# A change to a kernel

A Trainium2 kernel in raw Bass. Each change is traced through the code before it is run; then its result is given, and at the end why.

## The inputs

From the reference program:

~~~python
D_MODEL = 1024
BATCH = 1
SEQ = 512
DEPTH = 1
CHUNK = 64
N_MEM = 256
EPS = 1e-6
A_HEADS = 16
A_KV_HEADS = 2
A_HEAD_DIM = 64
A_GROUP = A_HEADS // A_KV_HEADS
WINDOW = 128
WIN_CHUNKS = WINDOW // CHUNK
KEY_SPAN = WIN_CHUNKS * CHUNK
REL_BUCKETS = 32
REL_MAX_DIST = WINDOW
X_HEADS = 4
X_HEAD_DIM = 128
POOL_WINDOWS = (2, 4, 8, 16)
POOL_GROUPS = len(POOL_WINDOWS)
POOL_GROUP_DIM = 128
POOL_WIDTH = POOL_GROUPS * POOL_GROUP_DIM
N_BRANCH = 3
D_FF = -(-8 * D_MODEL // 768) * 256
A_Q = A_HEADS * A_HEAD_DIM
A_KV = A_KV_HEADS * A_HEAD_DIM
X_Q = X_HEADS * X_HEAD_DIM
IN_COLS = A_Q + 2 * A_KV + X_Q + POOL_WIDTH + N_BRANCH * D_MODEL
kernel_name = "hybrid_swa_sink_pool_memxattn_block"
_drawn_inputs = setup_inputs
def setup_inputs(seed: int = 0) -> dict:
    key = jax.random.key(seed)
    ks = jax.random.split(key, 24)
    f32 = jnp.float32
    def nrm(k, shape, fan_in):
        return jax.random.normal(k, shape, f32) * (fan_in ** -0.5)
    def gain(k, shape):
        return jnp.ones(shape, f32) + 0.02 * jax.random.normal(k, shape, f32)
    L = DEPTH
    return {
        "x": jax.random.normal(ks[0], (BATCH, SEQ, D_MODEL), f32),
        "mem": jax.random.normal(ks[1], (BATCH, N_MEM, D_MODEL), f32),
        "norm_mix_pre": gain(ks[2], (L, D_MODEL)),
        "norm_mix_post": gain(ks[3], (L, D_MODEL)),
        "norm_mem": gain(ks[4], (L, D_MODEL)),
        "w_in": nrm(ks[5], (L, D_MODEL, IN_COLS), D_MODEL),
        "rel_bias": 0.1 * jax.random.normal(ks[6], (REL_BUCKETS, A_HEADS), f32),
        "attn_sinks": 0.5 * jax.random.normal(ks[7], (L, A_HEADS), f32),
        "w_mem_kv": nrm(ks[8], (L, D_MODEL, 2 * X_Q), D_MODEL),
        "w_pool_map": nrm(ks[9], (L, POOL_GROUPS, POOL_GROUP_DIM, POOL_GROUP_DIM), POOL_GROUP_DIM),
        "pool_scale": gain(ks[10], (L, POOL_WIDTH)),
        "w_branch_a": nrm(ks[11], (L, A_Q, D_MODEL), A_Q),
        "w_branch_x": nrm(ks[12], (L, X_Q, D_MODEL), X_Q),
        "w_branch_p": nrm(ks[13], (L, POOL_WIDTH, D_MODEL), POOL_WIDTH),
        "w_out": nrm(ks[14], (L, D_MODEL, D_MODEL), D_MODEL),
        "norm_ffn_pre": gain(ks[15], (L, D_MODEL)),
        "norm_ffn_post": gain(ks[16], (L, D_MODEL)),
        "w_ffn_gate": nrm(ks[17], (L, D_MODEL, D_FF), D_MODEL),
        "w_ffn_up": nrm(ks[18], (L, D_MODEL, D_FF), D_MODEL),
        "w_ffn_down": nrm(ks[19], (L, D_FF, D_MODEL), D_FF),
    }
def setup_inputs(seed=0):
    import zlib
    import numpy as np
    out = dict(_drawn_inputs(seed))
    spreads = {}
    factors = {'norm_mix_pre': 3.073,
     'norm_mix_post': 3.653,
     'norm_mem': 8.0,
     'rel_bias': 14.997,
     'attn_sinks': 64.0,
     'pool_scale': 9.841,
     'norm_ffn_pre': 3.447,
     'norm_ffn_post': 51.976}
    for name, (base, spread) in spreads.items():
        noise = np.random.default_rng([zlib.crc32(name.encode()), seed]).standard_normal(out[name].shape)
        drawn = base * np.exp(spread * noise) if base else spread * noise
        out[name] = __import__('jax').numpy.asarray(drawn.astype(out[name].dtype))
    for name, factor in factors.items():
        out[name] = (out[name] * factor).astype(out[name].dtype)
    return out
~~~

## The kernel

This version passes the check below. Parts that the changes do not touch are left out, as marked.

~~~python
import math
from contextlib import ExitStack
import numpy as np
import concourse.bass as bass
from concourse import mybir
F32 = mybir.dt.float32
F32R = mybir.dt.float32r
BF16 = mybir.dt.bfloat16
ALU = mybir.AluOpType
ACT = mybir.ActivationFunctionType
AX_X = mybir.AxisListType.X
P = 128
SEQ, D, N_MEM = 512, 1024, 256
TT, MT, KT = SEQ // P, N_MEM // P, D // P
CHUNK = 64
NC_ = SEQ // CHUNK
A_HEADS, HD, GROUPS = 16, 64, 2
KEYS = 2 * CHUNK
X_HEADS = 4
POOL_WINDOWS = (2, 4, 8, 16)
PAD = 16
D_FF = 2816
FT = D_FF // P
EPS = 1e-6
A_SCALE = float(HD) ** -0.5
X_SCALE = float(P) ** -0.5
REL_BUCKETS = 32
K_COL = A_HEADS * HD
V_COL = K_COL + P
QX_COL = V_COL + P
PIN_COL = QX_COL + X_HEADS * P
GATE_COL = PIN_COL + 4 * P
A_UNITS = GROUPS * NC_
X_UNITS = X_HEADS * 2
UNITS = A_UNITS + X_UNITS
KB = 1024
PAIR_OF = (2, 0, 1, 3)
WARM_UP = (30, 0, 0, 16)
EARLY = 3
X_AFTER = (2, 3, 5, 6)
TAIL = 8
def bucket_ranges():
    rel = np.arange(-(KEYS - 1), CHUNK)[::-1]
    nb, n = REL_BUCKETS // 2, np.abs(rel)
    exact = nb // 2
    large = exact + (np.log(np.maximum(n, 1) / exact) / np.log(KEYS / exact) * (nb - exact)).astype(np.int32)
    ids = (rel > 0) * nb + np.where(n < exact, n, np.minimum(large, nb - 1))
    cuts = [0] + [i for i in range(1, len(ids)) if ids[i] != ids[i - 1]] + [len(ids)]
    return [(a, b, int(ids[a])) for a, b in zip(cuts, cuts[1:])]
def plan():
    steps = [[("mem", h)] for h in range(2 * X_HEADS)]
    steps += [[("k", 0)], [("v", 0)]]
    steps += [[("q", j)] for j in range(8)]
    steps += [[("qx", h)] for h in range(X_HEADS)]
    steps += [[("pin", g)] for g in range(4)]
    def gates(jp):
        return [[("gate", 6 * jp + 2 * b + i)] for b in range(3) for i in range(2)]
    def merge(jp):
        a = [[("a", 2 * jp)], [("a", 2 * jp + 1)]]
        return a + [[("p", j), ("x", j)] for j in (2 * jp, 2 * jp + 1)]
    steps += gates(0) + gates(1)
    steps += merge(0) + gates(2) + merge(1) + gates(3) + merge(2) + merge(3)
    first = steps.index([("pin", 0)])
    for g in range(4):
        steps[first + 3 + 2 * g].append(("map", g))
    n = len(steps)
    stream = [("step", s) for s in range(n)]
    for c, at in ((1, n - 2), (0, n - 6)):
        stream[at:at] = [("out", 2 * c), ("out", 2 * c + 1)]
    stream += [("out", k) for k in range(4, KT)]
    stream += [("ffn", e) for e in range(2 * FT)]
    stream += [("down", k) for k in range(FT)]
    return steps, stream
def encoder_block(nc, x, mem, g_mix_pre, g_mix_post, g_mem, w_in, rel_bias, sinks, w_mem_kv, w_pool_map,
                  pool_scale, w_branch_a, w_branch_x, w_branch_p, w_out, g_ffn_pre, g_ffn_post,
                  w_gate, w_up, w_down, out):
    steps, stream = plan()
    NS = len(steps)
    tiles = [t for s in steps for t in s]
    tile_no = {t: n for n, t in enumerate(tiles)}
    step_end = np.cumsum([len(s) for s in steps]).tolist()
    at_stream = {g: n for n, g in enumerate(stream)}
    UNIT0 = steps.index([("q", 5)])
    copied_kinds = ("mem", "k", "v", "q", "qx", "pin", "gate")
    copied_no, merged_no = {}, {}
    for t in tiles:
        d = copied_no if t[0] in copied_kinds else merged_no
        d[t] = len(d) + 1
    def ap(t, offset, pattern):
        return bass.AP(t.tensor, t.offset + offset, pattern)
    def row_bcast(v, n=D):
        return ap(v, 0, [[0, P], [1, n]])
    BASE = 16512
    def sb(name, kb, shape, dt=F32):
        return nc.alloc_sbuf_tensor_at(name, shape, dt, offset=BASE + int(kb * KB))
    raw = [sb(f"raw{i}", 8 * i, [P, 2, 1024]) for i in range(2)]
    narrow_at = [16, 24, 32, 196]
    w_hi = [sb(f"w_hi{i}", a, [P, 8, P], F32R) for i, a in enumerate(narrow_at)]
    w_lo = [sb(f"w_lo{i}", a + 4, [P, 8, P], F32R) for i, a in enumerate(narrow_at)]
    hT_hi, hT_lo = sb("hT_hi", 40, [P, KT, SEQ], F32R), sb("hT_lo", 56, [P, KT, SEQ], F32R)
    memT_hi, memT_lo = sb("memT_hi", 72, [P, KT, N_MEM], F32R), sb("memT_lo", 80, [P, KT, N_MEM], F32R)
    gates = sb("gates", 72, [P, 12, SEQ])
    k_dup = sb("k_dup", 96, [P, GROUPS, CHUNK + SEQ])
    v_c = sb("v_c", 100.5, [P, NC_, P])
    bias = sb("bias", 104.5, [P, GROUPS, 4, KEYS])
    mv = sb("mv", 108.5, [P, MT, X_HEADS, P])
    probs = [sb(f"probs{i}", 112.5 + 2 * i, [P, 4, P]) for i in range(2)]
    probsT = sb("probsT", 116.5, [P, 4, P])
    pooled = [sb(f"pooled{i}", 118.5 + 2.0625 * i, [P, PAD + SEQ]) for i in range(4)]
    vT = sb("vT", 118.5, [P, CHUNK + SEQ])
    mrg_hi, mrg_lo = sb("mrg_hi", 96, [P, KT, SEQ], F32R), sb("mrg_lo", 112, [P, KT, SEQ], F32R)
    oa_hi, oa_lo = sb("oa_hi", 128, [P, 8, SEQ], F32R), sb("oa_lo", 144, [P, 8, SEQ], F32R)
    x_in = sb("x_in", 128, [P, TT, D])
    mem_in = sb("mem_in", 144, [P, MT, D])
    square0 = sb("square0", 152, [P, D])
    g_mem_b = sb("g_mem_b", 156, [P, D])
    q = sb("q", 160, [P, 4, NC_, 2, CHUNK])
    g_mix_pre_b = sb("g_mix_pre_b", 172, [P, D])
    ox_hi, ox_lo = sb("ox_hi", 160, [P, 4, SEQ], F32R), sb("ox_lo", 168, [P, 4, SEQ], F32R)
    op_hi, op_lo = sb("op_hi", 176, [P, 4, SEQ], F32R), sb("op_lo", 184, [P, 4, SEQ], F32R)
    mvT = sb("mvT", 176, [P, X_HEADS, N_MEM])
    rel_row = sb("rel_row", 180, [A_HEADS, 192])
    bias_back = sb("bias_back", 184, [P, GROUPS, 4, KEYS])
    relT = sb("relT", 181, [A_HEADS, REL_BUCKETS])
    qx = sb("qx", 192, [P, X_HEADS, SEQ])
    mk = sb("mk", 200, [P, X_HEADS, N_MEM])
    mixed = [sb(f"mixed{i}", 192 + 2 * i, [P, SEQ]) for i in range(2)]
    part = sb("part", 200, [P, SEQ])
    out_at = [40, 48, 56, 64, 72, 80, 88, 196]
    wo_hi = [sb(f"wo_hi{k}", a, [P, D], F32R) for k, a in enumerate(out_at)]
    wo_lo = [sb(f"wo_lo{k}", a + 4, [P, D], F32R) for k, a in enumerate(out_at)]
    x1 = sb("x1", 128, [P, TT, D])
    g_post_b = sb("g_post_b", 144, [P, D])
    h2T_hi, h2T_lo = sb("h2T_hi", 148, [P, KT, SEQ], F32R), sb("h2T_lo", 164, [P, KT, SEQ], F32R)
    y = [sb(f"y{i}", 180 + 4 * i, [P, D]) for i in range(2)]
    g_ffn_pre_b = sb("g_ffn_pre_b", 188, [P, D])
    f_hi, f_lo = sb("f_hi", 40, [P, FT, SEQ], F32R), sb("f_lo", 84, [P, FT, SEQ], F32R)
    silu = [sb(f"silu{i}", 180 + 2 * i, [P, SEQ]) for i in range(2)]
    prod = [sb(f"prod{i}", 184 + 2 * i, [P, SEQ]) for i in range(2)]
    down_at = [188, 16, 24, 32, 196, 148, 156, 164, 172]
    ND = len(down_at)
    wd_hi = [sb(f"wd_hi{k}", a, [P, D], F32R) for k, a in enumerate(down_at)]
    wd_lo = [sb(f"wd_lo{k}", a + 4, [P, D], F32R) for k, a in enumerate(down_at)]
    w_map = sb("w_map", 204, [P, 4, P])
    square1 = sb("square1", 204, [P, D], BF16)
    ident = sb("ident", 206, [P, P])
    small_at = [206.5]
    def small(name, shape):
        t = sb(name, small_at[0], shape)
        small_at[0] += 32 * math.ceil(4 * int(np.prod(shape[1:])) / 32) / KB
        return t
    sink = small("sink", [P, GROUPS, 4])
    scale_p = small("scale_p", [P, 4])
    inv_count = small("inv_count", [P, PAD])
    minus_half, warm = small("minus_half", [P, 1]), small("warm", [P, 1])
    part_meansq = small("part_meansq", [P, 26])
    meansq = small("meansq", [P, 20])
    rstd = small("rstd", [P, 20])
    row_max = [small(f"row_max{i}", [P, 4]) for i in range(2)]
    neg_max = [small(f"neg_max{i}", [P, 4]) for i in range(2)]
    sink_gap = [small(f"sink_gap{i}", [P, 4]) for i in range(2)]
    row_sum = [small(f"row_sum{i}", [P, 4]) for i in range(2)]
    denom = [small(f"denom{i}", [P, 4]) for i in range(2)]
    inv_denom = [small(f"inv_denom{i}", [P, 4]) for i in range(2)]
    assert small_at[0] <= 207.8
    rel_dram = nc.dram_tensor("rel_scratch", [A_HEADS, 192], F32, kind="Internal").ap()
    NORM_MEM, NORM_X, NORM_MIX, NORM_POST = 0, MT, MT + TT, MT + 3 * TT
    norm_parts = [1] * NORM_MIX + [2, 1] * TT + [2] * TT
    norm_part = [sum(norm_parts[:n]) for n in range(len(norm_parts))]
    with ExitStack() as ctx:
        pair = [ctx.enter_context(nc.psum_tensor(f"pair{i}", [P, 2, SEQ], F32)) for i in range(4)]
        def bk(i):
            return pair[i // 2][:, i % 2, :]
        def row_banks(t):
            return pair[PAIR_OF[t]][:, :, :].rearrange("p a b -> p (a b)")
        def row_bank(t, h):
            return bk(2 * PAIR_OF[t] + h)
        scores = pair[2]
        def sem(name):
            return ctx.enter_context(nc.semaphore(name))
        raw_in = [sem(f"raw_in{i}") for i in range(2)]
        mem_loaded = [sem(f"mem_loaded{i}") for i in range(MT)]
        x_loaded = [sem(f"x_loaded{i}") for i in range(TT)]
        x_again = [sem(f"x_again{i}") for i in range(TT)]
        gain_loaded = {n: sem(f"gain_{n}") for n in ("mem", "pre", "post", "ffn_pre", "ffn_post")}
        rel_loaded, rel_built, rel_saved, bias_loaded = (sem(n) for n in ("rel_loaded", "rel_built", "rel_saved", "bias_loaded"))
        smalls_loaded = sem("smalls_loaded")
        consts_ready, pads_ready, warmed = sem("consts_ready"), sem("pads_ready"), sem("warmed")
        pool_chain, vec_chain = sem("pool_chain"), sem("vec_chain")
        weights_hi, weights_split = sem("weights_hi"), sem("weights_split")
        squares_summed, rstd_ready = sem("squares_summed"), sem("rstd_ready")
        rows_normed, rows_turned, turned_hi, turned_split = (sem(n) for n in ("rows_normed", "rows_turned", "turned_hi", "turned_split"))
        tile_full, tile_copied, tile_merged = sem("tile_full"), sem("tile_copied"), sem("tile_merged")
        scores_full, scores_read, neg_max_ready, exps_done = (sem(n) for n in ("scores_full", "scores_read", "neg_max_ready", "exps_done"))
# ... lines 195 to 198 left out
        out_full, rows_gained, x1_ready = sem("out_full"), sem("rows_gained"), sem("x1_ready")
        ffn_full, silu_ready, prod_ready, f_hi_done, f_split = (sem(n) for n in ("ffn_full", "silu_ready", "prod_ready", "f_hi_done", "f_split"))
        down_used, down_full, result_ready, stored = (sem(n) for n in ("down_used", "down_full", "result_ready", "stored"))
        w_in_v = w_in.rearrange("(k p) n -> p k n", p=P)
# ... lines 203 to 205 left out
        wp_v, wx_v = (w.rearrange("(k p) n -> p k n", p=P) for w in (w_branch_p, w_branch_x))
        def chunk_halves(first):
            kind, n = first
            if kind in ("out", "down"):
                w = w_out if kind == "out" else w_down
                return [w[P * (n + i):P * (n + i + 1), :] for i in range(2)]
            if kind == "ffn":
                v, col = (gate_v, up_v)[(n // 2) % 2], 2 * P * (n // 4)
            else:
                t, i = steps[n][0]
                if t == "p":
# ... lines 217 to 221 left out
                elif t == "gate":
                    v, col = w_in_v, GATE_COL + D * (i % 6 // 2) + 2 * P * (i // 6)
                else:
                    v, col = w_in_v, {"k": K_COL, "q": 0, "qx": QX_COL, "pin": PIN_COL}[t] + P * i
            return [v[:, 4 * h:4 * h + 4, col:col + 2 * P] for h in range(2)]
        def raw_view(s):
            r = raw[s // 2 % 2]
            if stream[s][0] in ("out", "down"):
                return r[:, s % 2, :]
            return r[:, :, :].rearrange("p a (k c) -> p (a k) c", c=2 * P)[:, :, P * (s % 2):P * (s % 2) + P]
        def split_at(s):
            kind, n = stream[s]
            if kind == "step":
                return w_hi[n % 3][:, :, :], w_lo[n % 3][:, :, :]
            if kind == "ffn":
                return w_hi[n % 4][:, :, :], w_lo[n % 4][:, :, :]
            if kind == "out":
                return wo_hi[n][:, :], wo_lo[n][:, :]
            return wd_hi[n % ND][:, :], wd_lo[n % ND][:, :]
        def wait_split_free(eng, s):
# ... lines 242 to 246 left out
            elif kind == "out":
                eng.wait_ge(tile_full, len(tiles))
                eng.wait_ge(mrg_split, KT)
            elif kind == "ffn" and n < 3:
                eng.wait_ge(tile_full, len(tiles))
            elif kind == "ffn" and n == 3:
                eng.wait_ge(out_full, TT)
            elif kind == "ffn":
                eng.wait_ge(ffn_full, n - 3)
            elif kind == "down" and n == 0:
                eng.wait_ge(rows_turned, E_V + 2 * TT)
            elif kind == "down" and n < 4:
                eng.wait_ge(ffn_full, 2 * FT - 4 + n)
            elif kind == "down" and n < ND:
                eng.wait_ge(ffn_full, 2 * FT)
            elif kind == "down":
                eng.wait_ge(down_used, n - ND + 1)
        def split_hi(eng, s):
            if s % 2 == 0:
                eng.wait_ge(raw_in[s // 2 % 2], 32 * (s // 4 + 1))
            wait_split_free(eng, s)
            eng.activation(split_at(s)[0], raw_view(s), ACT.Copy).then_inc(weights_hi, 1)
        def split_lo(eng, s):
            eng.wait_ge(weights_hi, s + 1)
            hi, lo = split_at(s)
            eng.tensor_tensor(lo, raw_view(s), hi.bitcast(F32), ALU.subtract).then_inc(weights_split, 1)
        def stream_upto(step):
            return at_stream[("step", min(step + 2, NS - 1))] + 1
        def unit_of(u):
            if u < A_UNITS:
                return "a", u // NC_, u % NC_
            return "x", (u - A_UNITS) // 2, (u - A_UNITS) % 2
        def o_at(u, hi):
            kind, a, b = unit_of(u)
            if kind == "a":
                return (oa_hi if hi else oa_lo)[:, 4 * a:4 * a + 4, CHUNK * b:CHUNK * b + CHUNK]
            return (ox_hi if hi else ox_lo)[:, a, 2 * P * b:2 * P * b + 2 * P]
        def o_psum(u):
            v = bk(7)[:, 0:2 * P]
            return v.rearrange("p (j q) -> p j q", j=4) if u < A_UNITS else v
        def turned_at(e, hi):
            t, h = (e // 2, e % 2) if e < 2 * MT else (e // 2 - MT, e % 2)
            dst = ((memT_hi, memT_lo) if e < 2 * MT else (hT_hi, hT_lo))[0 if hi else 1]
            return dst[:, 4 * h:4 * h + 4, P * t:P * t + P]
        def as4(v):
            return v.rearrange("p (j q) -> p j q", j=4)
        E_MEM, E_X = 2 * MT, 2 * MT + 2 * TT
        E_MV, E_V = E_X + 2, E_X + 4
        FFN0 = at_stream[("ffn", 0)]
        RAW_FFN = [32 * ((FFN0 + 4 + 2 * h) // 4 + 1) for h in range(2)]
        def ffn_raw(i):
            return raw_view(FFN0 + i)
        block = ctx.enter_context(nc.Block())
        @block.sync
        def _(sp):
            chunks = len(stream) // 2
            def load_chunk(c):
                if c >= 2:
                    sp.wait_ge(weights_split, 2 * c - 2)
                for h, src in enumerate(chunk_halves(stream[2 * c])):
                    dst = raw[c % 2][:, h, :]
                    if len(src.shape) == 3:
                        dst = dst.rearrange("p (k n) -> p k n", k=4)
                    sp.dma_start(dst, src).then_inc(raw_in[c % 2], 16)
# ... lines 311 to 327 left out
            for i in range(4 * GROUPS):
# ... lines 329 to 333 left out
                for half in range(2):
                    head = 8 * g + 4 * (pr % 2) + pr // 2 + 2 * half
                    sp.dma_start(bias_back[64 * half:64 * half + 64, g, pr, :],
                                 ap(rel_dram, 192 * head, [[1, CHUNK], [1, KEYS]])).then_inc(bias_loaded, 16)
            last_out = at_stream[("out", KT - 1)] // 2
            for c in range(9, last_out + 1):
                load_chunk(c)
# ... lines 341 to 344 left out
            sp.dma_start(g_ffn_pre_b[:, :], row_bcast(g_ffn_pre)).then_inc(gain_loaded["ffn_pre"], 16)
            for c in range(FFN0 // 2, FFN0 // 2 + 2):
                load_chunk(c)
            with sp.Fori(1, FT // 2) as f:
                for j, v in enumerate((gate_v, up_v)):
                    c = FFN0 // 2 + j
                    sp.wait_ge(weights_split, 2 * c - 2 + 4 * f)
                    for h in range(2):
                        sp.dma_start(raw[c % 2][:, h, :].rearrange("p (k n) -> p k n", k=4),
                                     v[:, 4 * h:4 * h + 4, bass.ds(2 * P * f, 2 * P)]).then_inc(raw_in[c % 2], 16)
            sp.wait_ge(x1_ready, TT)
            sp.dma_start(g_post_b[:, :], row_bcast(g_ffn_post)).then_inc(gain_loaded["ffn_post"], 16)
            for c in range(at_stream[("down", 0)] // 2, chunks):
                load_chunk(c)
            for t in range(TT):
# ... lines 360 to 365 left out
        def _(pool):
# ... lines 367 to 377 left out
            def link(ins):
                chain[0] += 1
                ins.then_inc(pool_chain, 1)
                pool.wait_ge(pool_chain, chain[0])
            def inverse_rms(n):
                c = norm_part[n]
                pool.wait_ge(squares_summed, c + 1)
                link(pool.tensor_scalar(meansq[:, n:n + 1], part_meansq[:, c:c + 1], 1.0, EPS, ALU.mult, ALU.add))
                if norm_parts[n] == 2:
                    pool.wait_ge(squares_summed, c + 2)
                    link(pool.tensor_tensor(meansq[:, n:n + 1], meansq[:, n:n + 1], part_meansq[:, c + 1:c + 2], ALU.add))
                pool.tensor_tensor(rstd[:, n:n + 1], meansq[:, n:n + 1], minus_half[:, :], ALU.pow)\
                    .then_inc(rstd_ready, 1)
            for n in range(MT + TT):
                inverse_rms(n)
            pool.wait_ge(rows_turned, E_V)
            for i in range(4):
                pool.memset(pooled[i][:, 0:PAD], 0.0).then_inc(pads_ready, 1)
            pool.wait_ge(pads_ready, 6)
            for g, w in enumerate(POOL_WINDOWS):
# ... lines 398 to 402 left out
                while d < w:
                    nxt = pooled[2 + n % 2]
                    link(pool.tensor_tensor(nxt[:, PAD:], cur[:, PAD:], cur[:, PAD - d:PAD + SEQ - d], ALU.add))
                    cur, d, n = nxt, 2 * d, n + 1
                diff = pooled[2 + n % 2]
# ... lines 408 to 412 left out
        def diff_at(g):
            return pooled[2 + (g + 1) % 2]
        @block.scalar
        def _(act):
# ... lines 417 to 419 left out
            def mean_square(src, n, scratch, h=0):
                c = norm_part[n] + h
                act.activation(scratch, src, ACT.Square, scale=1.0 / math.sqrt(D),
                               accum_out=part_meansq[:, c:c + 1]).then_inc(squares_summed, 1)
                act.wait_ge(squares_summed, c + 1)
            def turn_hi(e):
                act.wait_ge(rows_turned, e + 1)
                act.activation(turned_at(e, True), as4(bk(4 + e % 4)), ACT.Copy).then_inc(turned_hi, 1)
            def probsT_copy(u):
                act.wait_ge(probs_turned, u + 1)
                if u >= 1:
                    act.wait_ge(o_full, u)
                act.activation(probsT[:, :, :], as4(bk(6)), ACT.Copy).then_inc(probsT_ready, 1)
            def exps(u):
# ... lines 434 to 436 left out
                if kind == "a":
# ... lines 438 to 440 left out
                    act.activation(sink_gap[u % 2][:, :], sink_gap[u % 2][:, :], ACT.Exp).then_inc(exps_done, 1)
                else:
                    act.wait_ge(probs_turned, u - 1)
                    flat = pr[:, :, :].rearrange("p (t m) k -> p t (m k)", t=2)
# ... lines 445 to 449 left out
            def o_hi(u):
                act.wait_ge(o_full, u + 1)
                act.activation(o_at(u, True), o_psum(u), ACT.Copy).then_inc(o_hi_done, 1)
            def take(t):
                kind, i = t
# ... lines 455 to 457 left out
                if kind == "mem":
                    dst = mk[:, i, :] if i < X_HEADS else mvT[:, i - X_HEADS, :]
                    act.activation(dst, src[:, 0:N_MEM], ACT.Copy).then_inc(tile_copied, 1)
                elif kind == "k":
# ... lines 462 to 474 left out
                elif kind == "pin":
                    if i >= 2:
                        act.wait_ge(pool_diff_ready, i - 1)
                    act.wait_ge(rows_turned, E_V)
                    act.activation(pooled[i % 2][:, PAD:], src, ACT.Copy).then_inc(tile_copied, 1)
                elif kind == "gate":
# ... lines 481 to 485 left out
            def sigmoids(j):
                for b in range(3):
                    i = 6 * (j // 2) + 2 * b + j % 2
                    act.wait_ge(tile_copied, copied_no[("gate", i)])
                    v = gates[:, i % 12, :]
                    act.activation(v, v, ACT.Sigmoid).then_inc(sigmoid_ready, 1)
            def merged_hi(j):
                act.wait_ge(mixed_ready, j + 1)
                act.activation(mrg_hi[:, j, :], mixed[j % 2][:, :], ACT.Copy).then_inc(mrg_hi_done, 1)
# ... lines 495 to 530 left out
            def h2_hi(t):
                for h in range(2):
                    act.wait_ge(rows_turned, E_V + 2 * t + h + 1)
                    act.activation(h2T_hi[:, 4 * h:4 * h + 4, P * t:P * t + P], as4(row_bank(t, h)), ACT.Copy)\
                        .then_inc(turned_hi, 1)
            n_out = at_stream[("ffn", 0)]
            while done < n_out:
                split_hi(act, done)
# ... lines 539 to 552 left out
            h2_hi(TT - 1)
            def ffn_step(f, i, first=False, last=False):
                act.wait_ge(ffn_full, 4 * f + i + 1)
                if last:
                    split_hi(act, at_stream[("down", i)])
                else:
                    if i % 2 == 0:
                        act.wait_ge(raw_in[(FFN0 + i) // 2 % 2], RAW_FFN[i // 2] + 32 * f)
                    act.activation(w_hi[i][:, :, :], ffn_raw(i), ACT.Copy).then_inc(weights_hi, 1)
                if i < 2:
                    if not first:
                        act.wait_ge(prod_ready, 2 * f - 1 + i)
                    act.activation(silu[i][:, :], bk(i), ACT.Silu).then_inc(silu_ready, 1)
                else:
                    act.wait_ge(prod_ready, 2 * f + i - 1)
                    act.activation(f_hi[:, bass.ds(2 * f + i - 2, 1), :].rearrange("p a b -> p (a b)"), prod[i - 2][:, :], ACT.Copy).then_inc(f_hi_done, 1)
            for i in range(4):
                ffn_step(0, i, first=True)
            with act.Fori(1, FT // 2 - 1) as f:
                for i in range(4):
                    ffn_step(f, i)
            for i in range(4):
                ffn_step(FT // 2 - 1, i, last=True)
            done = at_stream[("down", 4)]
            while done < len(stream):
                split_hi(act, done)
# ... lines 579 to 584 left out
        def _(dve):
            chain = [0]
            def link(ins):
                chain[0] += 1
                ins.then_inc(vec_chain, 1)
                dve.wait_ge(vec_chain, chain[0])
            def norm_rows(dst, src, n, gain):
                dve.wait_ge(rstd_ready, n + 1)
                dve.scalar_tensor_tensor(out=dst, in0=src, scalar=rstd[:, n:n + 1], in1=gain, op0=ALU.mult,
                                         op1=ALU.mult).then_inc(rows_normed, 1)
            def turn_lo(e):
                dve.wait_ge(turned_hi, e + 1)
                dve.tensor_tensor(turned_at(e, False), as4(bk(4 + e % 4)), turned_at(e, True).bitcast(F32),
                                  ALU.subtract).then_inc(turned_split, 1)
            def maxima(u):
                kind, a, b = unit_of(u)
                pr, mx = probs[u % 2], row_max[u % 2]
                dve.wait_ge(scores_full, u + 1)
                if kind == "a":
# ... lines 604 to 622 left out
                    dve.tensor_scalar(neg_max[u % 2][:, :], mx[:, :], -1.0, None, ALU.mult).then_inc(neg_max_ready, 1)
                else:
                    link(dve.tensor_reduce(mx[:, 0:2], scores[:, :, 0:N_MEM], AX_X, ALU.max))
                    dve.tensor_scalar(neg_max[u % 2][:, 0:2], mx[:, 0:2], -X_SCALE, None, ALU.mult)\
                       .then_inc(neg_max_ready, 1)
            def normalise(u):
# ... lines 629 to 631 left out
                if kind == "a":
                    link(dve.tensor_tensor(denom[u % 2][:, :], row_sum[u % 2][:, :], sink_gap[u % 2][:, :], ALU.add))
                    link(dve.reciprocal(r[:, :], denom[u % 2][:, :]))
                    v, n, w = pr[:, :, :], 4, KEYS
                else:
                    link(dve.reciprocal(r[:, 0:2], row_sum[u % 2][:, 0:2]))
                    v, n, w = pr[:, :, :].rearrange("p (t m) k -> p t (m k)", t=2), 2, N_MEM
                dve.tensor_tensor(v, v, r[:, 0:n].unsqueeze(2).to_broadcast([P, n, w]), ALU.mult)\
                   .then_inc(probs_ready, 1)
            def o_lo(u):
                dve.wait_ge(o_hi_done, u + 1)
                dve.tensor_tensor(o_at(u, False), o_psum(u), o_at(u, True).bitcast(F32), ALU.subtract)\
                   .then_inc(o_split, 1)
            def map_lo(g):
                dve.wait_ge(map_hi_done, g + 1)
                dve.scalar_tensor_tensor(out=op_lo[:, g, :], in0=bk(tile_no[("map", g)] % 4), scalar=scale_p[:, g:g + 1],
                                         in1=op_hi[:, g, :].bitcast(F32), op0=ALU.mult, op1=ALU.subtract)\
                   .then_inc(tile_merged, 1)
            def merge(t):
# ... lines 651 to 656 left out
                if kind == "p" and j >= 1:
                    dve.wait_ge(mixed_ready, j)
                dst = mixed[j % 2] if kind == "a" else part
                dve.tensor_tensor(dst[:, :], bk(n % 4), gate, ALU.mult).then_inc(tile_merged, 1)
                dve.wait_ge(tile_merged, merged_no[t])
                if kind != "a":
                    ins = dve.tensor_tensor(mixed[j % 2][:, :], mixed[j % 2][:, :], part[:, :], ALU.add)
                    if kind == "p":
                        link(ins)
                    else:
                        ins.then_inc(mixed_ready, 1)
            def merged_lo(j):
                dve.wait_ge(mrg_hi_done, j + 1)
                dve.tensor_tensor(mrg_lo[:, j, :], mixed[j % 2][:, :], mrg_hi[:, j, :].bitcast(F32), ALU.subtract)\
                   .then_inc(mrg_split, 1)
                dve.wait_ge(mrg_split, j + 1)
# ... lines 673 to 682 left out
            for s in range(NS):
# ... lines 684 to 713 left out
                if s == 11:
                    for e in range(E_X, E_V):
                        dve.wait_ge(rows_turned, e + 1)
                        if e < E_MV:
                            dst = mv[:, e - E_X, :, :]
                        else:
                            dst = v_c[:, 4 * (e - E_MV):4 * (e - E_MV) + 4, :]
                        dve.tensor_copy(dst, as4(bk(4 + e % 4))).then_inc(turned_split, 1)
                if 0 <= u < UNITS:
                    normalise(u)
# ... lines 724 to 727 left out
            def gained(t, h, n, number):
                dve.wait_ge(squares_summed, norm_part[n] + h + 1)
                dve.tensor_tensor(y[t % 2][:, 512 * h:512 * h + 512], row_bank(t, h),
                                  g_post_b[:, 512 * h:512 * h + 512], ALU.mult).then_inc(rows_gained, 1)
                dve.wait_ge(rows_gained, number)
            def add_rows(t, n, lo, hi):
                return dve.scalar_tensor_tensor(out=x1[:, t, lo:hi], in0=y[t % 2][:, lo:hi], scalar=rstd[:, n:n + 1],
                                                in1=x1[:, t, lo:hi], op0=ALU.mult, op1=ALU.add)
            def h2_lo(t):
                for h in range(2):
                    dve.wait_ge(turned_hi, E_X + 2 * t + h + 1)
                    dst = (slice(None), slice(4 * h, 4 * h + 4), slice(P * t, P * t + P))
                    dve.tensor_tensor(h2T_lo[dst], as4(row_bank(t, h)), h2T_hi[dst].bitcast(F32), ALU.subtract)\
                       .then_inc(turned_split, 1)
            while done < at_stream[("ffn", 0)]:
                split_lo(dve, done)
                done += 1
            dve.wait_ge(gain_loaded["post"], 16)
            dve.wait_ge(gain_loaded["ffn_pre"], 16)
            for t in range(TT):
# ... lines 748 to 750 left out
                if t >= 2:
                    dve.wait_ge(rows_turned, E_V + 2 * t - 2)
                for h in range(2):
                    gained(t, h, NORM_MIX + 2 * t, 2 * t + h + 1)
# ... lines 755 to 762 left out
            h2_lo(TT - 1)
            def ffn_step(f, i, last=False):
                dve.wait_ge(ffn_full, 4 * f + i + 1)
                if i >= 2:
                    dve.wait_ge(silu_ready, 2 * f + i - 1)
                    dve.tensor_tensor(prod[i - 2][:, :], silu[i - 2][:, :], bk(i), ALU.mult).then_inc(prod_ready, 1)
                if last:
                    split_lo(dve, at_stream[("down", i)])
                else:
                    dve.wait_ge(weights_hi, FFN0 + 4 + i + 1 + 4 * f)
                    dve.tensor_tensor(w_lo[i][:, :, :], ffn_raw(i), w_hi[i][:, :, :].bitcast(F32), ALU.subtract)\
                       .then_inc(weights_split, 1)
                if i >= 2:
                    dve.wait_ge(f_hi_done, 2 * f + i - 1)
                    n = bass.ds(2 * f + i - 2, 1)
                    dve.tensor_tensor(f_lo[:, n, :].rearrange("p a b -> p (a b)"), prod[i - 2][:, :],
                                      f_hi[:, n, :].rearrange("p a b -> p (a b)").bitcast(F32), ALU.subtract).then_inc(f_split, 1)
                    dve.wait_ge(f_split, 2 * f + i - 1)
            for i in range(4):
                ffn_step(0, i)
            with dve.Fori(1, FT // 2 - 1) as f:
                for i in range(4):
                    ffn_step(f, i)
            for i in range(4):
                ffn_step(FT // 2 - 1, i, last=True)
            done = at_stream[("down", 4)]
            while done < len(stream):
                split_lo(dve, done)
# ... lines 791 to 801 left out
        def _(pe):
            def three(dst, whi, wlo, xhi, xlo, first, last, swap=False):
                pairs = [(whi, xhi), (whi, xlo), (wlo, xhi)]
                if swap:
                    pairs = [(xhi, whi), (xhi, wlo), (xlo, whi)]
                for n, (a, b) in enumerate(pairs):
                    ins = pe.matmul(dst, a, b, start=first and n == 0, stop=last and n == 2)
                return ins
            def turn_to(dst, src):
                for i in range(4):
                    ins = pe.transpose(dst[:, P * i:P * i + P], src[:, P * i:P * i + P], ident[:, :])
                ins.then_inc(rows_turned, 1)
            def turn_rows(src, e):
                pe.wait_ge(rows_normed, e // 2 + 1)
                if E_MEM <= e:
                    pe.wait_ge(turned_split, e - 3)
                turn_to(bk(4 + e % 4), src)
            def tile(t, s, midway=None):
                kind, i = t
                n = tile_no[t]
                dst = bk(n % 4)
                if n >= 4:
                    before = tiles[n - 4]
                    if before in copied_no:
                        pe.wait_ge(tile_copied, copied_no[before])
                    else:
                        pe.wait_ge(tile_merged, merged_no[before])
                if kind == "map":
                    pe.wait_ge(pool_diff_ready, i + 1)
                    pe.matmul(dst, w_map[:, i, :], diff_at(i)[:, PAD:], start=True, stop=True).then_inc(tile_full, 1)
                    return
                whi, wlo = w_hi[s % 3], w_lo[s % 3]
                pe.wait_ge(weights_split, at_stream[("step", s)] + 1)
                if kind == "mem":
                    xhi, xlo, dst = memT_hi, memT_lo, dst[:, 0:N_MEM]
                elif kind in ("a", "p", "x"):
                    xhi, xlo = {"a": (oa_hi, oa_lo), "p": (op_hi, op_lo), "x": (ox_hi, ox_lo)}[kind]
                else:
                    xhi, xlo = hT_hi, hT_lo
                if kind == "mem" and i == 0:
                    pe.wait_ge(turned_split, E_MEM - 1)
                if kind == "k":
                    pe.wait_ge(turned_split, E_X)
                if kind == "a":
                    pe.wait_ge(o_split, A_UNITS)
                if kind == "p":
                    pe.wait_ge(tile_merged, merged_no[("map", 3)])
                if kind == "x":
                    pe.wait_ge(o_split, UNITS)
                ks = {"p": range(4), "x": range(4, 8)}.get(kind, range(8))
                for k in ks:
                    kx = k - 4 if kind == "x" else k
                    if kind == "mem" and i == 0 and k == 4:
                        pe.wait_ge(turned_split, E_MEM)
                    ins = three(dst, whi[:, k, :], wlo[:, k, :], xhi[:, kx, :], xlo[:, kx, :],
                                k == ks[0], k == ks[-1])
                    if midway and k == ks[len(ks) // 2 - 1]:
                        midway()
                ins.then_inc(tile_full, 1)
            def unit_scores(u):
                kind, a, b = unit_of(u)
                if u >= 1:
                    pe.wait_ge(scores_read if u <= A_UNITS else exps_done, u)
                else:
                    pe.wait_ge(turned_split, E_V)
                if kind == "a":
                    pe.wait_ge(tile_copied, copied_no[("q", 4 * a + 3)])
                    for pr in range(4):
                        lo = 64 * (pr // 2)
                        ins = pe.matmul(scores[:, pr // 2, KEYS * (pr % 2):KEYS * (pr % 2) + KEYS],
                                        q[lo:lo + 64, 2 * a + pr % 2, b, :, :].rearrange("p j t -> p (j t)"),
                                        k_dup[lo:lo + 64, a, CHUNK * b:CHUNK * b + KEYS], start=True, stop=True)
                else:
                    pe.wait_ge(tile_copied, copied_no[("qx", a)])
                    for i in range(2):
                        at = P * (2 * b + i)
                        ins = pe.matmul(scores[:, i, 0:N_MEM], qx[:, a, at:at + P], mk[:, a, :], start=True, stop=True)
                ins.then_inc(scores_full, 1)
            def unit_turn(u):
                pe.wait_ge(probs_ready, u + 1)
                if u >= 1:
                    pe.wait_ge(probsT_ready, u)
                for i in range(4):
                    dst = i if u < A_UNITS else 2 * (i % 2) + i // 2
                    ins = pe.transpose(bk(6)[:, P * dst:P * dst + P], probs[u % 2][:, i, :], ident[:, :])
                ins.then_inc(probs_turned, 1)
            def unit_out(u):
                kind, a, b = unit_of(u)
                pe.wait_ge(probsT_ready, u + 1)
                if u >= 1:
                    pe.wait_ge(o_split, u)
                if kind == "a":
                    for half in range(2):
                        ins = pe.matmul(bk(7)[64 * half:64 * half + 64, 0:2 * P], v_c[:, b, 64 * a:64 * a + 64],
                                        probsT[:, 2 * half:2 * half + 2, :], start=True, stop=True)
                else:
                    for m in range(MT):
                        ins = pe.matmul(bk(7)[:, 0:2 * P], mv[:, m, a, :], probsT[:, 2 * m:2 * m + 2, :],
                                        start=(m == 0), stop=(m == MT - 1))
                ins.then_inc(o_full, 1)
            def warm_up(n, bank):
                for _ in range(n):
                    pe.transpose(bk(bank)[:, 0:P], ident[:, :], ident[:, :])
            pe.wait_ge(consts_ready, PAD + 2)
            warm_up(WARM_UP[0], 7)
            for m in range(MT):
                warm_up(WARM_UP[1 + m], 7)
                for h in range(2):
                    turn_rows(mem_in[:, m, 512 * h:512 * h + 512], 2 * m + h)
            warm_up(WARM_UP[1 + MT], 3)
            for s in range(NS):
                u = s - UNIT0
                if 0 <= u < UNITS:
                    unit_scores(u)
                midway = (lambda: unit_turn(u - 1)) if 0 <= u - 1 < UNITS else None
                for t in steps[s]:
                    tile(t, s, midway)
                    midway = None
                if 0 <= u - 1 < UNITS:
                    unit_out(u - 1)
                if s in X_AFTER:
                    t = X_AFTER.index(s)
                    for h in range(2):
                        turn_rows(x_in[:, t, 512 * h:512 * h + 512], E_MEM + 2 * t + h)
                if s == 10:
                    pe.wait_ge(tile_copied, copied_no[("v", 0)])
                    for m in range(MT):
                        e = E_X + m
                        pe.wait_ge(turned_split, e - 3)
                        for h in range(X_HEADS):
                            ins = pe.transpose(bk(4 + e % 4)[:, P * h:P * h + P], mvT[:, h, P * m:P * m + P], ident[:, :])
                        ins.then_inc(rows_turned, 1)
                    for half in range(2):
                        e = E_MV + half
                        pe.wait_ge(turned_split, e - 3)
                        for i in range(4):
                            c = 4 * half + i
                            ins = pe.transpose(bk(4 + e % 4)[:, P * i:P * i + P], vT[:, CHUNK * c:CHUNK * c + P], ident[:, :])
                        ins.then_inc(rows_turned, 1)
            def turn_h2(t):
                pe.wait_ge(rows_normed, MT + TT + t + 1)
                for h in range(2):
                    turn_to(row_bank(t, h), y[t % 2][:, 512 * h:512 * h + 512])
            for t in range(TT):
                if t == 1:
                    pe.wait_ge(tile_merged, merged_no[tiles[-1]])
                for k in range(KT):
                    if t == 0:
                        pe.wait_ge(weights_split, at_stream[("out", k)] + 1)
                        pe.wait_ge(mrg_split, k + 1)
                    for h in range(2):
                        ins = three(row_bank(t, h), wo_hi[k][:, 512 * h:512 * h + 512], wo_lo[k][:, 512 * h:512 * h + 512],
                                    mrg_hi[:, k, P * t:P * t + P], mrg_lo[:, k, P * t:P * t + P],
                                    k == 0, k == KT - 1, swap=True)
                    if t >= 1 and k == 6:
                        turn_h2(t - 1)
                ins.then_inc(out_full, 1)
            def ffn_part(e, lo, hi):
                for k in range(KT):
                    ins = three(bk(e % 4)[:, lo:hi], w_hi[e % 4][:, k, :], w_lo[e % 4][:, k, :],
                                h2T_hi[:, k, lo:hi], h2T_lo[:, k, lo:hi], k == 0, k == KT - 1)
                return ins
            for e in range(EARLY):
                if e == EARLY - 1:
                    turn_h2(TT - 1)
                pe.wait_ge(weights_split, at_stream[("ffn", e)] + 1)
                pe.wait_ge(turned_split, E_V + 6)
                ffn_part(e, 0, 3 * P)
            pe.wait_ge(turned_split, E_V + 8)
            for e in range(EARLY):
                ffn_part(e, 3 * P, SEQ).then_inc(ffn_full, 1)
            def ffn_step(f, i, first=False):
                pe.wait_ge(weights_split, FFN0 + i + 1 + 4 * f)
                if not first:
                    pe.wait_ge(silu_ready if i < 2 else prod_ready, 2 * f - 1 + i % 2)
                ffn_part(i, 0, SEQ).then_inc(ffn_full, 1)
            for i in range(EARLY, 4):
                ffn_step(0, i, first=True)
            with pe.Fori(1, FT // 2) as f:
                for i in range(4):
                    ffn_step(f, i)
            def down(t, k, halves=(0, 1)):
                s = k % ND
                for h in halves:
                    ins = three(row_bank(t, h), wd_hi[s][:, 512 * h:512 * h + 512], wd_lo[s][:, 512 * h:512 * h + 512],
                                f_hi[:, k, P * t:P * t + P], f_lo[:, k, P * t:P * t + P],
                                k == 0, k == FT - 1, swap=True)
                return ins
            pe.wait_ge(turned_split, E_V + 8)
            for k in range(FT - TAIL):
                pe.wait_ge(weights_split, at_stream[("down", k)] + 1)
                pe.wait_ge(f_split, k + 1)
                for t in (0, 3, 1, 2):
                    if k == 0 and t == 1:
                        pe.wait_ge(silu_ready, FT)
                        pe.wait_ge(prod_ready, FT)
                    ins = down(t, k)
                ins.then_inc(down_used, 1)
            for t in range(TT):
                for h in range(2):
                    for k in range(FT - TAIL, FT):
                        if t == 0 and h == 0:
                            pe.wait_ge(weights_split, at_stream[("down", k)] + 1)
                            pe.wait_ge(f_split, k + 1)
                        ins = down(t, k, (h,))
                    ins.then_inc(down_full, 1)
_INS = ["x", "mem", "norm_mix_pre", "norm_mix_post", "norm_mem", "w_in", "rel_bias", "attn_sinks", "w_mem_kv",
        "w_pool_map", "pool_scale", "w_branch_a", "w_branch_x", "w_branch_p", "w_out", "norm_ffn_pre",
        "norm_ffn_post", "w_ffn_gate", "w_ffn_up", "w_ffn_down"]
def kernel(**inputs):
    import concourse.bacc as bacc
    from concourse.bass_utils import run_bass_kernel_spmd
    nc = bacc.Bacc("TRN2", target_bir_lowering=False, num_devices=1)
    arrays, args = {}, []
    for name in _INS:
        a = np.ascontiguousarray(inputs[name])
        if name != "rel_bias":
            a = a[0]
        if name == "rel_bias":
            a = a.T
        elif name == "pool_scale":
            a = a.reshape(4, P).T
        elif name == "attn_sinks":
            a = a.reshape(GROUPS, 2, 2, 2).transpose(2, 0, 3, 1)
        a = np.ascontiguousarray(a)
        arrays[f"in_{name}"] = a
        args.append(nc.dram_tensor(f"in_{name}", a.shape, mybir.dt.from_np(a.dtype), kind="ExternalInput").ap())
    result = nc.dram_tensor("result", (SEQ, D), F32, kind="ExternalOutput").ap()
    encoder_block(nc, *args, result)
    r = run_bass_kernel_spmd(nc, [arrays], core_ids=[0])
    return r.results[0]["result"].reshape(1, SEQ, D)
~~~

## The check

Each version is built for the chip and then run in the instruction-level simulator with its race detector on. The run must end, and the outputs must be finite and agree with the reference within bounds. A version can fail by a data race, a semaphore race, a deadlock, NaN or inf, wrong values, a read of memory that it has not written, or a refusal by the build. The simulator fills memory that was never written with NaN and refuses most reads of bytes that still belong to an earlier tile.

## Change 1, to the kernel above

~~~diff
--- before.py
+++ after.py
@@ -36,7 +36,6 @@
 KB = 1024
 PAIR_OF = (2, 0, 1, 3)
 WARM_UP = (30, 0, 0, 16)
-EARLY = 3
 X_AFTER = (2, 3, 5, 6)
 TAIL = 8
 def bucket_ranges():
@@ -961,25 +960,20 @@
                     ins = three(bk(e % 4)[:, lo:hi], w_hi[e % 4][:, k, :], w_lo[e % 4][:, k, :],
                                 h2T_hi[:, k, lo:hi], h2T_lo[:, k, lo:hi], k == 0, k == KT - 1)
                 return ins
-            for e in range(EARLY):
-                if e == EARLY - 1:
+            for i in range(4):
+                if i == 3:
                     turn_h2(TT - 1)
-                pe.wait_ge(weights_split, at_stream[("ffn", e)] + 1)
-                pe.wait_ge(turned_split, E_V + 6)
-                ffn_part(e, 0, 3 * P)
+                pe.wait_ge(weights_split, FFN0 + i + 1)
+                pe.wait_ge(turned_split, E_V + (4 if i < 2 else 6))
+                ffn_part(i, 0, SEQ // 2)
             pe.wait_ge(turned_split, E_V + 8)
-            for e in range(EARLY):
-                ffn_part(e, 3 * P, SEQ).then_inc(ffn_full, 1)
-            def ffn_step(f, i, first=False):
-                pe.wait_ge(weights_split, FFN0 + i + 1 + 4 * f)
-                if not first:
-                    pe.wait_ge(silu_ready if i < 2 else prod_ready, 2 * f - 1 + i % 2)
-                ffn_part(i, 0, SEQ).then_inc(ffn_full, 1)
-            for i in range(EARLY, 4):
-                ffn_step(0, i, first=True)
+            for i in range(4):
+                ffn_part(i, SEQ // 2, SEQ).then_inc(ffn_full, 1)
             with pe.Fori(1, FT // 2) as f:
                 for i in range(4):
-                    ffn_step(f, i)
+                    pe.wait_ge(weights_split, FFN0 + i + 1 + 4 * f)
+                    pe.wait_ge(silu_ready if i < 2 else prod_ready, 2 * f - 1 + i % 2)
+                    ffn_part(i, 0, SEQ).then_inc(ffn_full, 1)
             def down(t, k, halves=(0, 1)):
                 s = k % ND
                 for h in halves:
~~~

### Trace

**1. Hunks, in order.**
- Constants: `EARLY = 3` goes.
- PE, first FFN tiles: the early pass now covers four tiles (i = 0..3, banks 0..3, `w_hi[0..3]`/`w_lo[0..3]`) over columns 0:256 instead of three over 0:384. `turn_h2(TT - 1)` moves from before e = 2 to before i = 3. The wait for i < 2 drops from `turned_split` E_V+6 to E_V+4.
- PE, second pass: four tiles over columns 256:512, each incrementing `ffn_full`. `ffn_step` is removed and its separate call for tile 3 goes.
- PE `Fori`: the body is written inline with the same waits and `ffn_part(i, 0, SEQ)`.

**2. Column coverage.** `SEQ // 2` is 256, that is tokens of t = 0 and 1. Pass one writes [0:256) and pass two [256:512) of banks 0, 1, 2, 3. Every column is written once, with k = 0..7 and three products per k. The moving operand and the output are both 256 columns wide, within one bank of 512 fp32. This closes at once.

**3. Does E_V+4 cover the data read by tiles 0 and 1?** DVE increments `turned_split` E_V times before the post-mix phase: memory and x halves up to E_X, then four copies at s == 11. `h2_lo(t)` adds two per t, in program order. E_V+4 therefore means that `h2_lo(0)` and `h2_lo(1)` completed, whose writes are `slice(P * t, P * t + P)`, columns 0:256 over all eight k. Each one waited on `turned_hi` at E_X + 2t + h + 1, so ACT's `h2T_hi` writes for those columns are also complete. `turned_hi` counts only E_X earlier events, because mv and v_c do not pass through `turn_hi`, so the offset is right. The data read by the early pass exists.

**4. Are banks 0 and 1 free at E_V+4?** `PAIR_OF = (2, 0, 1, 3)` gives t = 0 banks 4,5; t = 1 banks 0,1; t = 2 banks 2,3; t = 3 banks 6,7. Banks 0 and 1 hold the transposed rows of t = 1, whose last readers are `h2_hi(1)` and `h2_lo(1)`. The earlier readers (`gained(1, h, ...)` and the square sum) come before `turn_h2(1)` through `rows_normed`. E_V+4 closes both banks. At that moment ACT and DVE may work on banks 2,3 and 6,7, which are not banks 0,1. No collision follows.

**5. Banks 2 and 3.** Tiles 2 and 3 wait for E_V+6, so `h2_lo(2)` has read bank 2 (h = 0) and bank 3 (h = 1), and `h2_hi(2)` precedes it. Tile 3 formerly started after E_V+8; the lower value is still enough for bank 3, because t = 3 lives in banks 6,7. PE's own `turn_h2(3)` writes 6,7 after `rows_normed` reaches MT+TT+4, past the `gained(3)` reads and the square sums that feed rstd.

**6. Accumulation bits.** Pass two starts with `k == 0` start=True in a bank that already holds finished columns 0:256. The PSUM page of the Trainium skill says that the first matmul's flag clears the bits of the whole bank on the written quadrants but not the data. Is any group still open? For bank 0 the pass-one group ended with k = 7 before pass two begins, and nothing accumulates onto columns 0:256 afterwards. The same holds for banks 1 to 3. In the Fori trips one group covers 0:512 and begins with start=True, so stale bits do not matter.

**7. Can the later `turn_h2(3)` deadlock?** PE now passes `weights_split >= FFN0 + 3` (i = 2) before it issues `turn_h2(3)`; formerly it passed only FFN0 + 2. Could the split of ffn 2 wait on that turn?
- ACT: the first `ffn_step` after `h2_hi(TT - 1)` already writes `w_hi[0]` for stream item FFN0+4. The DVE counterpart waits `weights_hi, FFN0 + 4 + i + 1`, so items FFN0..FFN0+3 must be counted earlier. Nothing but a function definition stands between `h2_hi(TT - 1)` and those steps, so the four splits precede `h2_hi(TT - 1)` in ACT's order.
- DVE: the same count puts its four splits before `h2_lo(TT - 1)`. Its printed wait on turns in the row loop is `rows_turned, E_V + 2 * t - 2`, at most E_V+4, met by `turn_h2(1)`.
- Conditions of the splits: ffn n < 3 waits `tile_full`; n == 3 waits `out_full, TT`, met at the end of PE's t = 3 loop, before this code.
- SP: the chunk with ffn 2,3 waits `weights_split` at FFN0, the out splits, which PE needed already.
The exact lines of the row loops on ACT and DVE are left out; the counts above fix their place relative to the last h2 step. The E_V+6 wait before the turn needs `turn_h2(2)`, issued inside the t = 3 out loop at k == 6. Before the change e = 0 waited for E_V+6 ahead of the turn as well. No cycle is found.

**8. Tile 3's wait on weights.** i = 3 issues `turn_h2(3)` and then waits for FFN0+4. That split depends on `out_full`, `raw_in` and the previous DVE work, not on `ffn_full`. `w_hi[3]` at 196 and `w_lo[3]` at 200 overlay `wo_hi[7]`/`wo_lo[7]`, whose last matmuls finished at `out_full` = TT. DVE follows through `weights_hi`. The wait is met and the bytes are free.

**9. Reuse of the weight slots and of y.** Pass two reads `w_hi[i]` again. ACT overwrites `w_hi[0]` only after `ffn_full >= 1`, now given by the last matmul of tile 0's second half, and i = 1, 2, 3 go the same way with 2, 3, 4. DVE's `w_lo[i]` waits likewise. PE matmuls complete in order, so pass one is also complete. `silu[0]` and `silu[1]` overlay y[0] and `prod` overlays y[1]. `ffn_full` 1 comes after E_V+8, which needs the transposes of both y buffers. Closed by `pe.wait_ge(turned_split, E_V + 8)`.

**10. Fori, f = 1, 5, 10.** At f = 1: weights FFN0+5..FFN0+8; i = 0, 1 wait `silu_ready` 1, 2; i = 2, 3 wait `prod_ready` 1, 2. At f = 5 the values are FFN0+21..24 and 9, 10. At f = 10 they are FFN0+41..44 and 19, 20. `ffn_full` totals 4 + 40 = 44 = 2·FT, and the order 0,1,2,3 matches ACT and DVE. Banks 0,1 are read by silu and banks 2,3 by prod, so each wait names the reader of its bank.

**11. Names.** `FFN0` is defined before the Block, and no printed use of `EARLY` or the PE `ffn_step` remains. `e` and `i` are passed as arguments to `ffn_part`. Shapes and dtypes of the operands are unchanged in kind.

**12. Weighing.** No fault is found. The riskiest access is tile 0's write to bank 0 under the lowered wait, closed by `turned_split` E_V+4 after `h2_lo(1)`. The next is the moved turn, closed by the count that puts all four early splits ahead of the last h2 step. The forecast is a pass, with a small remainder for the row loops left out.

Verdict before the run: it passes the check (chance of passing: 93 in 100).

### Result

The version passed the check.

## Why change 1 passed

A near version failed with a data race:

~~~text
PsumBankConflict: PSUM bank conflict (core 0): PE WRITE(pair1) and the earlier Activation READ(pair1) both use PSUM bank 2, partitions 0-31, and nothing orders them: the earlier instruction is Activation instruction #344 and engine PE is only synchronized with Activation instructions through #343.
Prior Instruction I-1295 : ACT Activation wait:S[rows_turned]>=21 out=[dt.float32r@h2T_hi_117_set+256:[[4096, 128], [512, 4], [1, 128]]] in=[dt.float32@pair1_set:[[1024, 128], [1, 512]], 0, 1, 0] func=ActivationFunctionType.Copy  update:S[turned_hi]++1
[cut]
~~~

From that version to this one:

~~~diff
--- before.py
+++ after.py
@@ -965,5 +965,5 @@
                     turn_h2(TT - 1)
                 pe.wait_ge(weights_split, FFN0 + i + 1)
-                pe.wait_ge(turned_split, E_V + 4)
+                pe.wait_ge(turned_split, E_V + (4 if i < 2 else 6))
                 ffn_part(i, 0, SEQ // 2)
             pe.wait_ge(turned_split, E_V + 8)
~~~

The place most easily broken is the early FFN pass, which writes banks 0 to 3 while ACT and DVE still drain transposed rows from PSUM. `PAIR_OF = (2, 0, 1, 3)` puts the rows of t = 1 in banks 0 and 1, and those of t = 2 in banks 2 and 3. With E_V = 16, `turned_split` at 20 shows that `h2_lo(1)` is done, and 22 shows that `h2_lo(2)` is done. `pe.wait_ge(turned_split, E_V + (4 if i < 2 else 6))` gives each tile the count that frees its bank.

The near version used E_V + 4 for all four tiles. Its message names an Activation read of pair1 that waited for `rows_turned` >= 21, which is `h2_hi(2)` with h = 0, reading bank 2. PE was synchronised with Activation only up to #343, and the read is #344. The PE write to bank 2 is thus likely `ffn_part(2, 0, SEQ // 2)`, the first unprotected write there. Columns 0:256 of `h2T` were ready at 20, so the inputs were sound and only the bank was not free.

The rule on two engines in one bank and quadrant comes from the PSUM page of the Trainium skill, and the message applies it.

On a chip. No chip run of this version is shown, and a pass in the simulator leaves that open.

The trace in hindsight. The forecast was right. Steps 4 and 5 decided it: they map t = 1 to banks 0 and 1 and t = 2 to banks 2 and 3, and find that E_V+4 and E_V+6 free them. Step 3 covers the data side. Step 7 places the early splits by counts, since the row loops on ACT and DVE are left out. The run ended, which settles the doubt about a deadlock from the moved `turn_h2(TT - 1)`. The near version's conflict bears out step 5: for bank 2 the count E_V+4 is too low, although it suffices for the columns read.

To carry over. When a change starts matmuls earlier in PSUM banks that still hold another phase's rows, check the wait twice per tile: once for the operand columns it reads, and once for the last reader of the bank it writes. The two counts can differ between tiles of one loop.
